# A change to a kernel

A Trainium2 kernel in raw Bass. Each change is traced through the code before it is run; then its result is given, and at the end why.

## The inputs

From the reference program:

~~~python
D_MODEL = 1024
BATCH = 1
SEQ = 256
DEPTH = 2
D_MIX = 2 * D_MODEL
SSD_WIDTH = D_MIX // 2
SSD_HEAD_DIM = 64
SSD_HEADS = SSD_WIDTH // SSD_HEAD_DIM
SSD_GROUPS = 2
SSD_STATE = 64
SSD_CONV = 4
SSD_CHUNK = 128
D_XBC = SSD_WIDTH + 2 * SSD_GROUPS * SSD_STATE
D_SSD_IN = SSD_WIDTH + D_XBC + SSD_HEADS
MLSTM_WIDTH = D_MIX // 4
MLSTM_HEAD_DIM = 128
MLSTM_HEADS = MLSTM_WIDTH // MLSTM_HEAD_DIM
MLSTM_CONV = 4
MLSTM_CHUNK = 128
D_MLSTM_IN = 2 * MLSTM_WIDTH + 2 * MLSTM_HEADS
RWKV_WIDTH = D_MIX // 4
RWKV_HEAD_DIM = 64
RWKV_HEADS = RWKV_WIDTH // RWKV_HEAD_DIM
RWKV_DECAY_RANK = 64
RWKV_AAA_RANK = 64
RWKV_GATE_RANK = 128
D_RWKV_IN = 3 * RWKV_WIDTH + RWKV_DECAY_RANK + RWKV_AAA_RANK + RWKV_GATE_RANK
D_IN = D_SSD_IN + D_MLSTM_IN + D_RWKV_IN
D_FF = 2816
FFN_HALF = 0.5
EPS = 1e-6
RWKV_GN_EPS = 64e-5
_first_inputs = first_inputs
_narrow_inputs = first_inputs
CTX_LEN = 256
GRID_W = 64
N_MIXERS = 2
FFN_DIM = 2816
N_FOURIER_GROUPS = 4
RET_HEADS = 4
N_MOD = 9
def setup_inputs(seed=0):
    out = dict(first_inputs(seed))
    for name, value in second_inputs(seed + 1).items():
        if name != "x":
            out[name + "_2"] = value
    return out
def setup_inputs(seed=0):
    import zlib
    import numpy as np
    out = dict(_drawn_inputs(seed))
    spreads = {}
    factors = {'ctx_2': 7.327,
     'c_ctx_2': 6.366,
     'ada_b_2': 8.0,
     'norm_g_2': 8.0,
     'final_g_2': 7.871,
     'four_b_2': 64.0,
     'ret_decay_2': 7.111}
    for name, (base, spread) in spreads.items():
        noise = np.random.default_rng([zlib.crc32(name.encode()), seed]).standard_normal(out[name].shape)
        drawn = base * np.exp(spread * noise) if base else spread * noise
        out[name] = jnp.asarray(drawn.astype(out[name].dtype))
    for name, factor in factors.items():
        out[name] = (out[name] * factor).astype(out[name].dtype)
    return out
~~~

## The kernel

This version passes the check below. Parts that the changes do not touch are left out, as marked.

~~~python
from contextlib import ExitStack
import numpy as np
import concourse.bass as bass
from concourse import mybir
F32 = mybir.dt.float32
F32R = mybir.dt.float32r
ALU = mybir.AluOpType
ACT = mybir.ActivationFunctionType
AX = mybir.AxisListType.X
P = 128
DECAY = float(np.exp(-0.5))
COLS1 = [("n1", 8), ("nm", 8), ("n2", 8), ("cw", 56), ("cb", 14), ("sn", 8), ("mn", 4), ("mu", 14),
# ... lines 13 to 17 left out
ROWS = 27648
# ... lines 19 to 22 left out
        self.sem, self.n, self.at, self.counting = sem, 0, {}, True
# ... lines 24 to 26 left out
    def mark(self, *key):
        line = self.line
        line.n += 1
        if line.counting:
            line.at[(self.who, *key)] = line.at[(self.who, "end")] = line.n
        return line.sem, 1
    def __getitem__(self, key):
        key = (self.who, *key) if isinstance(key, tuple) else (self.who, key)
# ... lines 35 to 37 left out
class Loads:
    def __init__(self, sem, count=1):
        self.sem, self.all = sem, (sem, 16 * count)
    def mark(self):
        return self.sem, 16
# ... lines 43 to 49 left out
        self.eng, self.chained, self.seen, self.before = eng or Counting(), chained, {}, None
        self.counting = eng is None
    def wait_ge(self, sem, n):
        if n > self.seen.get(sem.name, 0):
            self.seen[sem.name] = n
            if not self.counting:
                self.eng.wait_ge(sem, n)
# ... lines 57 to 60 left out
    def mark(self, part, *key):
        inc = part.mark(*key)
        self.before = part.line.sem, part.line.n
        return inc
def mm(p, o, l, r, start=True, stop=True):
    return p().matmul(o, l, r, start=start, stop=stop, skip_group_check=True)
def mm3(p, o, wh, wl, xh, xl, start, stop):
    mm(p, o, wh, xh, start, False)
    mm(p, o, wh, xl, False, False)
    return mm(p, o, wl, xh, False, stop)
def bc(a, n):
    return a.unsqueeze(1).broadcast_to([a.shape[0], n, a.shape[1]])
def bl(a, n):
    return a.unsqueeze(2).broadcast_to([a.shape[0], a.shape[1], n])
def v256(b):
    return b[:, :].rearrange("p (a b) -> p a b", b=256)
# ... lines 77 to 80 left out
def half(c):
    return slice((c % 2) * 256, (c % 2) * 256 + 256)
# ... lines 83 to 85 left out
    def take(self, name, *shape, dt=F32):
        t = self.nc.alloc_sbuf_tensor_at(self.name + name, [P, *shape], dt, offset=self.at)
        self.at += (4 * int(np.prod(shape)) + 31) // 32 * 32
        assert self.at <= END
        return t[tuple(ALL for _ in range(len(shape) + 1))]
# ... lines 91 to 96 left out
        self.nc, self.A, self.ctx = nc, A, ctx
# ... lines 98 to 102 left out
        self.far = at[3]
# ... lines 104 to 110 left out
        self.rows = m.take("rows", 120)
        self.mods = m.take("mods", 2, 72, 2)
        self.sil = m.take("sil", 8, 2)
        self.st = m.take("st", 512)
# ... lines 115 to 117 left out
        self.ps = [ctx.enter_context(nc.psum_tensor(f"ps{i}", [P, 512], F32)) for i in range(8)]
# ... lines 119 to 132 left out
    def sem(self, name):
        return self.ctx.enter_context(self.nc.semaphore("s_" + name))
    def line(self, kind, engine):
        key = f"{kind}_{engine}"
        if key not in self.lines:
# ... lines 138 to 143 left out
    def area(self, his=2):
        return Map(self.nc, self.free + (8192 if his == 3 else 0))
# ... lines 146 to 179 left out
        first = 0
# ... lines 181 to 209 left out
        _, _, _, _, i, count, _ = self.tiles[r]
# ... lines 211 to 218 left out
        s, n, r, width, _ = self.weights[w]
        before = self.hislot[w][1]
# ... lines 221 to 225 left out
        s, n, r, width, _ = self.weights[w]
# ... lines 227 to 230 left out
        for src, width, s, _, i, _, before in self.tiles:
# ... lines 232 to 245 left out
        for pos, which in enumerate(self.order):
# ... lines 247 to 256 left out
    def __init__(self, K, kind, who, after=()):
        self.K, self.after, self.tiles, self.mine, self.last_of = K, after, {}, [], {}
        self.pe, self.ac, self.dv, self.po = (Part(K.line(kind, e), who) for e in ("pe", "act", "dve", "pool"))
# ... lines 260 to 264 left out
    def ready(self, p, n):
        w = self.mine[n]
        p.wait_ge(*self.K.wdv[w])
        return self.K.high(w), self.K.low(w)
    def tensor(self, p):
        for _ in range(self.phases):
# ... lines 271 to 276 left out
        self.x, self.first, self.late = Loads(K.sem("x")), Loads(K.sem("first"), 2), Loads(K.sem("late"), 4)
    def sync(self, sp):
        K, A = self.K, self.K.A
# ... lines 280 to 289 left out
        K, A = self.K, self.K.A
# ... lines 291 to 316 left out
        self.banks = []
    def vector(self, v):
        K, acc = self.K, self.K.acc
# ... lines 320 to 342 left out
        K, l, c = self.K, t // 18, 4 * (t % 18)
# ... lines 344 to 348 left out
        K = self.K
# ... lines 350 to 373 left out
    def __init__(self, K, who, before, rows, hs, xs, o, scale, bias=None, mod=None, turn=None):
        super().__init__(K, "norm", who)
        self.before, self.rows, self.hs, self.scale, self.bias, self.mod = before, rows, hs, scale, bias, mod
# ... lines 377 to 381 left out
    def ready(self, e, c):
        e.wait_ge(*self.dv["lo", c * len(self.pairs) // 8])
# ... lines 384 to 393 left out
        K = self.K
        for _ in self.rows:
# ... lines 396 to 409 left out
        halves = [slice(0, 512), slice(512, 1024)]
# ... lines 411 to 462 left out
        K, at = self.K, 8 * (3 * j + 1)
# ... lines 464 to 480 left out
        self.l, self.j, self.rows, self.phases, self.half = l, j, 2 * n, 2 * n + 1, half
        self.gb, self.dg, self.bank = gb, dg, bank
    def vector(self, v):
        K = self.K
# ... lines 485 to 521 left out
        self.gates, self.rows, self.rot = gates, rows, rot
# ... lines 523 to 528 left out
        v().tensor_tensor(x, x, o, ALU.add).then_inc(*v.mark(s.dv, "add", k, t, h))
# ... lines 530 to 534 left out
        self.rows = rows
# ... lines 536 to 544 left out
class Ffn(Stage):
    def __init__(self, K, who, norm, finish, gu, down, parts, nt, rot, hf):
        super().__init__(K, "ffn", who)
        self.norm, self.finish, self.parts, self.nt = norm, finish, parts, nt
        self.his, self.places = (3, 8) if nt == 2 else (2, 7)
        self.rot, self.hf, self.tail, self.loads = rot, hf, nt, ()
# ... lines 551 to 568 left out
        ps = self.K.ps
# ... lines 570 to 580 left out
        K, nt, N, hs, hf = self.K, self.nt, 128 * self.nt, self.norm.hs, self.hf
# ... lines 582 to 636 left out
    def scalar(self, a):
        N = 128 * self.nt
# ... lines 639 to 663 left out
    def vector(self, v):
        N = 128 * self.nt
        self.enter(v)
        J = 0
# ... lines 668 to 689 left out
    def __init__(self, K, who, before, gain, junk, src, result=None, ctx=None):
        super().__init__(K, "rows", who)
        self.before, self.gain, self.junk, self.src, self.result, self.ctx = before, gain, junk, src, result, ctx
# ... lines 693 to 702 left out
        K = self.K
# ... lines 704 to 718 left out
        K = self.K
# ... lines 720 to 746 left out
        far = Map(K.nc, K.far)
        self.xc, self.dg = far.take(who + "xc", 14, 256), far.take(who + "dg", 2, 24)
        assert far.at <= K.far + 2 * 8192
        self.yT = m.take(who + "yT", 16, 256)
        out = m.over(who + "out")
        self.ys = out.split("ys", 16, 256)
        first = m.at
# ... lines 754 to 769 left out
        self.S = scan.take("S", 4, 4, 64)
# ... lines 771 to 783 left out
    wh, wl = (w.rearrange("p (k n) -> p k n", k=8) for w in s.ready(p, n))
# ... lines 785 to 795 left out
        self.l, self.M, self.norm = l, M, norm
# ... lines 797 to 806 left out
        A, l, small = self.K.A, self.l, self.M.small
# ... lines 808 to 812 left out
        K = self.K
# ... lines 814 to 825 left out
        K, us = self.K, self.M.us
# ... lines 827 to 837 left out
class Prep(Stage):
# ... lines 839 to 841 left out
        self.l, self.M = l, M
# ... lines 843 to 848 left out
    def tensor(self, p):
        K, M, ps = self.K, self.M, self.K.ps
        t1, A, D = M.t[1], self.ac, self.dv
# ... lines 852 to 890 left out
        M, (q, T), b = self.M, divmod(n, 2), self.K.ps[n % 4]
# ... lines 892 to 900 left out
    def scalar(self, a):
        K, M, l, ps = self.K, self.M, self.l, self.K.ps
        t0, t1, t2, t3 = M.t
# ... lines 904 to 922 left out
        a().activation(M.sgw, M.sgw, ACT.Exp, scale=-DECAY).then_inc(*a.mark(self.ac, "before"))
# ... lines 924 to 926 left out
        a().activation(t2, M.cwb, ACT.Exp, scale=DECAY).then_inc(*a.mark(self.ac, "grow"))
        a.wait_ge(*self.pe["rk", 3])
        a.wait_ge(*self.dv["d4"])
        a().activation(t3, M.be, ACT.Exp, scale=DECAY).then_inc(*a.mark(self.ac, "rest"))
        a().activation(M.Wc.rearrange("p c a -> p (c a)").unsqueeze(2), cw4[:, :, 63:64], ACT.Exp,
                       scale=-DECAY).then_inc(*a.mark(self.ac, "Wc"))
        a().activation(M.cwb, M.cwb, ACT.Exp, scale=-DECAY).then_inc(*a.mark(self.ac, "fall"))
# ... lines 934 to 937 left out
    def vector(self, v):
        K, M, l, ps = self.K, self.M, self.l, self.K.ps
        t0, t1, t2, t3 = M.t
# ... lines 941 to 943 left out
        D = self.dv
        self.enter(v)
        for c in range(4):
            v().tensor_scalar(t0[:, c, :], k_[:, c, :], K.col(l, "kk", c), None, ALU.mult).then_inc(*v.mark(D, "kk", c))
# ... lines 948 to 997 left out
class Inv(Stage):
# ... lines 999 to 1001 left out
        self.M = M
    def tensor(self, p):
        K, M, ps = self.K, self.M, self.K.ps
        E, D, A, G = self.pe, self.dv, self.ac, self.po
        self.enter(p)
        for T in range(2):
# ... lines 1008 to 1065 left out
            for i in range(2):
# ... lines 1067 to 1071 left out
                for h in range(8):
                    c, j = divmod(h, 2)
                    hs, os = slice(h * 64, (h + 1) * 64), slice(64 * j, 64 * j + 64)
# ... lines 1075 to 1080 left out
    def scalar(self, a):
        K, M, ps = self.K, self.M, self.K.ps
        self.enter(a)
        for T in range(2):
# ... lines 1085 to 1091 left out
            for q in range(2):
                a.wait_ge(*self.pe["nT", T, q])
                a().activation(M.nT[:, T * 8 + 4 * q:T * 8 + 4 * q + 4, :], v128(ps[1 + q]), ACT.Copy,
                               scale=-1.0).then_inc(*a.mark(self.ac, "nT", T, q))
            a.wait_ge(*self.pe["nTT", T])
            a().activation(M.nTT[:, :, T * 128:T * 128 + 128], v128(ps[3]), ACT.Copy,
                           scale=-1.0).then_inc(*a.mark(self.ac, "nTT", T))
# ... lines 1099 to 1101 left out
        K, M, ps, D = self.K, self.M, self.K.ps, self.dv
# ... lines 1103 to 1150 left out
        K, M, G = self.K, self.M, self.po
# ... lines 1152 to 1173 left out
class Scan(Stage):
# ... lines 1175 to 1177 left out
        self.l, self.M = l, M
        self.mu, self.va = (K.st[:, at:at + 16].rearrange("p (j a) -> p j a", j=2) for at in (16, 32))
    def tensor(self, p):
        K, M, ps, E, D = self.K, self.M, self.K.ps, self.pe, self.dv
        S = M.S
# ... lines 1183 to 1202 left out
        for j in range(2):
            js = slice(64 * j, 64 * j + 64)
            b = ps[2 + j]
            for T in range(2):
                for c in range(4):
                    u = T * 8 + 2 * c + j
                    rg = slice((T * 4 + c) * 64, (T * 4 + c + 1) * 64)
# ... lines 1210 to 1231 left out
        M, l = self.M, self.l
# ... lines 1233 to 1235 left out
        for _ in range(3):
# ... lines 1237 to 1244 left out
    def gpsimd(self, g):
        self.enter(g)
        for _ in range(6):
            yield
        for j in range(2):
            va = self.va[:, j, :]
# ... lines 1251 to 1257 left out
        v().tensor_reduce(self.va[:, j, :], Ybj[:, :, j, :], AX, ALU.add).then_inc(*v.mark(self.dv, "va", j))
    def vector(self, v):
        K, M, l, ps, E, D = self.K, self.M, self.l, self.K.ps, self.pe, self.dv
        S = M.S
# ... lines 1262 to 1301 left out
class Rest(Stage):
# ... lines 1303 to 1305 left out
        self.M, self.norm, self.prep = M, norm, prep
# ... lines 1307 to 1313 left out
    def tensor(self, p):
        K, M, E, hx = self.K, self.M, self.pe, self.M.hx
        for q in range(7):
            wh, wl = (w.rearrange("p (k n) -> p k n", k=8) for w in self.ready(p, q))
# ... lines 1318 to 1329 left out
        wh, wl = (w.rearrange("p (k n) -> p k n", k=8) for w in self.ready(p, 7))
# ... lines 1331 to 1340 left out
        for q in range(3):
            p.wait_ge(*(self.ev.ac["n", 0, 1] if q == 2 else self.ev.dv["conv", 13 if q else 11]))
            p.wait_ge(*self.ev.ac["dg"])
            for kh in range(2):
                n = 8 + 2 * q + kh
                wh, wl = (w.rearrange("p (k n) -> p k n", k=4) for w in self.ready(p, n))
                for T in range(2):
                    c = slice(T * 128, (T + 1) * 128)
                    for k in range(4):
                        kk = 4 * kh + k
# ... lines 1351 to 1355 left out
class RestOut(Stage):
# ... lines 1357 to 1359 left out
        self.l, self.M, self.rest, self.inv = l, M, rest, inv
        rest.ev = self
    def scalar(self, a):
        K, M, E = self.K, self.M, self.rest.pe
# ... lines 1364 to 1386 left out
    def vector(self, v):
        K, M, D = self.K, self.M, self.dv
        for c in range(14):
# ... lines 1390 to 1398 left out
            for s in range(1, 4):
                key = ("conv", c) if s == 3 else ("tap", c, s)
# ... lines 1401 to 1403 left out
        for _ in range(11):
# ... lines 1405 to 1426 left out
        a().activation(t, t, ACT.Exp, scale=-1.0).then_inc(*a.mark(self.ac, "exp"))
        a().activation(t, t, ACT.Ln, bias=1.0).then_inc(*a.mark(self.ac, "ln"))
class Ssd(Turned):
    phases = 17
    def __init__(self, K, l, M, scan, proj):
        super().__init__(K, "ssd", f"ssd{l}", [scan, proj])
        self.l, self.M, self.proj = l, M, proj
        st = K.st
# ... lines 1435 to 1439 left out
        K, M, ps, E, D, A = self.K, self.M, self.K.ps, self.pe, self.dv, self.ac
# ... lines 1441 to 1504 left out
        M = self.M
# ... lines 1506 to 1508 left out
    def scalar(self, a):
        K, M, ps, E, D, A = self.K, self.M, self.K.ps, self.pe, self.dv, self.ac
# ... lines 1511 to 1530 left out
        a().activation(M.Ss, ps[0][:, :], ACT.Copy).then_inc(*a.mark(A, "ss"))
# ... lines 1532 to 1539 left out
        for i, y in enumerate(self.groups):
            a().activation(M.Xt[:, 0, 0:512], y, ACT.Square, accum_out=self.gm[:, i:i + 1]).then_inc(*a.mark(A, "sq", i))
        yield
        yield
    def decay(self, a, n):
        a.wait_ge(*self.dv["dec", n])
        x = self.M.Ms[n % 3]
        a().activation(x, x, ACT.Exp).then_inc(*a.mark(self.ac, "dec", n))
    def vector(self, v):
        K, M, ps, E, D, A = self.K, self.M, self.K.ps, self.pe, self.dv, self.ac
# ... lines 1550 to 1554 left out
        v().tensor_scalar(self.nA, self.nA, -1.0, None, ALU.mult).then_inc(*v.mark(D, "A"))
        v.wait_ge(*self.proj.ac["dg"])
        v().tensor_tensor(two(self.dt), M.dg[:, :, 0:16], bc(K.rows[:, R0:R0 + 16], 2), ALU.add).then_inc(*v.mark(D, "raw"))
# ... lines 1558 to 1560 left out
        v().tensor_tensor(two(self.ad), two(self.dt), bc(self.nA, 2), ALU.mult).then_inc(*v.mark(D, "ad"))
# ... lines 1562 to 1574 left out
        for n in range(8):
# ... lines 1576 to 1583 left out
            v().tensor_tensor(x, x, bc(M.cb[:, g, T, :], 4), ALU.mult).then_inc(*v.mark(D, "M", n))
# ... lines 1585 to 1602 left out
    def segments(self, v, n):
        K, M, T, g, q = self.K, self.M, n // 4, n // 2 % 2, n % 2
# ... lines 1605 to 1607 left out
        for m in range(4):
            h = 16 * T + 8 * g + 4 * q + m
            key = ("dec", n) if m == 3 else ("seg", n, m)
            v().scalar_tensor_tensor(out=M.Ms[n % 3][:, m, :], in0=K.ps[1 + n % 2][:, m * 128:(m + 1) * 128],
                                     scalar=self.nac[:, h:h + 1], in1=K.negT, op0=ALU.add,
                                     op1=ALU.add).then_inc(*v.mark(self.dv, *key))
# ... lines 1614 to 1621 left out
    def gpsimd(self, g):
# ... lines 1623 to 1634 left out
        g.wait_ge(*self.ac["sq", 3])
        g().tensor_scalar(self.gm, self.gm, 1.0 / 512, 1e-6, ALU.mult, ALU.add).then_inc(*g.mark(self.po, "ms"))
        g().tensor_tensor(self.gm, self.gm, K.st[:, 500:501].broadcast_to([P, 4]), ALU.pow).then_inc(*g.mark(self.po, "r"))
        yield
        yield
class Mlstm(Turned):
# ... lines 1641 to 1657 left out
    def tensor(self, p):
# ... lines 1659 to 1663 left out
        for n in range(4):
# ... lines 1665 to 1667 left out
            x.then_inc(*p.mark(E, "qk", n))
            yield
        p.wait_ge(*A["qk", 0])
# ... lines 1671 to 1674 left out
        for T in range(2):
            p.wait_ge(*A["qk", 1 + T])
# ... lines 1677 to 1680 left out
        p.wait_ge(*D["lf"])
        p.wait_ge(*A["qk", 3])
        for T in range(2):
            mm(p, ps[7][:, 4 * T:4 * T + 4], K.tri, self.lf[:, 4 * T:4 * T + 4])
        mm(p, ps[7][:, 8:12], K.ones, self.lf[:, 0:4]).then_inc(*p.mark(E, "sum"))
# ... lines 1686 to 1740 left out
    def scalar(self, a):
# ... lines 1742 to 1744 left out
        for n in range(4):
            i, q = divmod(n, 2)
            a.wait_ge(*E["qk", n])
            a().activation((self.qT, self.kT)[i][:, 2 * q:2 * q + 2, :], v256(ps[4 + n]), ACT.Copy,
                           scale=(1.0, sc)[i]).then_inc(*a.mark(A, "qk", n))
            yield
        a.wait_ge(*E["kt"])
        a().activation(M.kt, v128(ps[4]), ACT.Copy, scale=sc).then_inc(*a.mark(A, "kt"))
        yield
        for T in range(2):
            a.wait_ge(*E["v", T])
            a().activation(self.vt[:, T, :, :], v128(ps[5 + T]), ACT.Copy).then_inc(*a.mark(A, "v", T))
# ... lines 1757 to 1760 left out
        a().activation(self.wend, self.wend, ACT.Exp).then_inc(*a.mark(A, "wend"))
# ... lines 1762 to 1764 left out
        a().activation(self.wi, self.wi, ACT.Exp).then_inc(*a.mark(A, "wi"))
        a().activation(self.em, self.nmt, ACT.Exp).then_inc(*a.mark(A, "em"))
        yield
        for T in range(2):
            for h in range(4):
                x = self.Dm[T][:, h, :]
                a().activation(x, x, ACT.Exp, bias=self.nmt[:, 4 * T + h:4 * T + h + 1]).then_inc(*a.mark(A, "w", T, h))
        yield
        a.wait_ge(*E["Cs"])
        a().activation(self.Cs, v128(ps[6]), ACT.Copy).then_inc(*a.mark(A, "Cs"))
        a.wait_ge(*E["nv"])
        a().activation(M.nv, ps[7][:, 0:4], ACT.Copy).then_inc(*a.mark(A, "nv"))
        yield
        for T in range(2):
            yield
            a.wait_ge(*E["pt", T])
            a().activation(M.PT[T], v128(ps[4 if T else 5]), ACT.Copy).then_inc(*a.mark(A, "pt", T))
# ... lines 1782 to 1789 left out
        for i, x in enumerate(self.rows):
            a().activation(self.Dm[0][:, 0, :], x, ACT.Square, accum_out=self.gm[:, i:i + 1]).then_inc(*a.mark(A, "sq", i))
        yield
        yield
    def vector(self, v):
# ... lines 1795 to 1797 left out
        li, lf, bcu, mi, il, bend, mpv, wend, t4 = (self.li, self.lf, self.bcu, self.mi, self.il, self.bend, self.mpv,
# ... lines 1799 to 1804 left out
        v().tensor_tensor(self.g8, M.dg[:, :, 16:24], bc(K.rows[:, R0 + 48:R0 + 56], 2), ALU.add).then_inc(*v.mark(D, "g"))
        v().tensor_copy(two(li), self.g8[:, :, 0:4]).then_inc(*v.mark(D, "li"))
        v().tensor_scalar(two(lf), self.g8[:, :, 4:8], -1.0, None, ALU.mult).then_inc(*v.mark(D, "raw"))
# ... lines 1808 to 1810 left out
        v().tensor_copy(self.nl, lf).then_inc(*v.mark(D, "nl"))
        v().tensor_scalar(lf, lf, -1.0, None, ALU.mult).then_inc(*v.mark(D, "lf"))
# ... lines 1813 to 1873 left out
    def gpsimd(self, g):
# ... lines 1875 to 1877 left out
        g.wait_ge(*self.ac["sq", 7])
# ... lines 1879 to 1883 left out
class Out(Stage):
# ... lines 1885 to 1893 left out
    def tensor(self, p):
# ... lines 1895 to 1897 left out
        for q in range(7):
            parts = [(q + i, c) for i in range(2 if q == 6 else 1) for c in range(2)]
            order = [(a, t) for t in range(2) for a in parts] if q == 6 else [(a, t) for a in parts for t in range(2)]
            for at, ((n, chunk), t) in enumerate(order):
                wh, wl = (w.rearrange("p (c n) -> p c n", n=1024)[:, chunk, :] for w in self.ready(p, n))
# ... lines 1903 to 1916 left out
    def scalar(self, a):
        self.enter(a)
        for i in range(4):
            s = slice(4 * i, 4 * i + 4)
            a().activation(self.ys[0][:, s, :], self.yT[:, s, :], ACT.Copy).then_inc(*a.mark(self.ac, "ys", i))
# ... lines 1922 to 1946 left out
class Fourier(Stage):
    his, phases, places, tail = 2, 15, 7, 4
    def __init__(self, K, who, before, l, rows, finish):
# ... lines 1950 to 1956 left out
        self.first, self.second = Loads(K.sem("four_first")), Loads(K.sem("four_second"), 2)
# ... lines 1958 to 1968 left out
    def tensor(self, p):
# ... lines 1970 to 1972 left out
        for s in range(2):
            for i in range(24):
# ... lines 1975 to 1984 left out
                elif i < 16:
                    t, g = divmod(i - 8, 4)
                    p.wait_ge(*self.first.all)
# ... lines 1988 to 2006 left out
        for q in range(4):
            wh, wl = (w.rearrange("p (c n) -> p c n", n=1024) for w in self.ready(p, q))
# ... lines 2009 to 2023 left out
    def scalar(self, a):
        K, E, A, l = self.K, self.pe, self.ac, self.l
        a().dma_start(self.d1, K.A["c_dft1"]).then_inc(*self.first.mark())
        self.norm_act(a, 0)
        yield
        for s in range(2):
            for i in range(24):
# ... lines 2031 to 2039 left out
                elif 8 <= i < 16 and not self.mine_dve(n):
                    t, g = divmod(i - 8, 4)
                    a.wait_ge(*E["use", n])
                    a().activation(self.Z[:, t, g, :], self.bank(n)[:, :], ACT.Copy).then_inc(*a.mark(A, "e", n))
                elif i >= 16:
                    c = i - 16
                    a.wait_ge(*self.dv["e", n])
                    a().activation(self.fs[0][:, c, s * 256:(s + 1) * 256], self.rot[:, c % 2, :],
                                   ACT.Copy).then_inc(*a.mark(A, "hi", s, c))
# ... lines 2049 to 2055 left out
    def norm_act(self, a, s):
        for t in range(2):
            for h in range(2):
                c = slice(512 * h, 512 * h + 512)
                self.before.row(a, 2 * s + t, h)
                a().activation(self.xs[s][:, t, c], self.rows[2 * s + t][:, c], ACT.Square, scale=1.0 / 32,
                               accum_out=self.ms[:, t, h:h + 1]).then_inc(*a.mark(self.ac, "sq", s, t, h))
        for t in range(2):
            a.wait_ge(*self.po["r", s, t])
            a().activation(self.xs[s][:, t, 512:1024], self.rows[2 * s + t][:, 512:1024], ACT.Copy,
                           scale=self.r[:, t:t + 1]).then_inc(*a.mark(self.ac, "xs", s, t))
# ... lines 2067 to 2105 left out
    def norm_dve(self, v, s):
        for t in range(2):
            v.wait_ge(*self.ac["sq", s, t, 1])
# ... lines 2109 to 2114 left out
    def gpsimd(self, g):
        for i in range(9):
            if i in (0, 3):
                s = i // 3
                for t in range(2):
                    r = self.r[:, t:t + 1]
                    g.wait_ge(*self.dv["ms", s, t])
                    g().tensor_tensor(r, r, self.K.st[:, 500:501], ALU.pow).then_inc(*g.mark(self.po, "r", s, t))
            if i < 8:
                yield
        for _ in range(7):
            yield
class Ret(Stage):
    his, phases, places = 2, 26, 6
# ... lines 2129 to 2145 stand in the diff
                if n < 24:
# ... lines 2147 to 2222 stand in the diff
            if h < 3:
                self.project(p, h + 1, 1)
            p.wait_ge(*D["yn", h, 1])
            for q in range(2):
                for m in range(2):
                    for t in range(2):
                        c = 2 * q + m
                        x = p().transpose(ps[4 + q][:, (2 * m + t) * 128:(2 * m + t + 1) * 128],
                                          self.y[:, t, c * 128:(c + 1) * 128], K.ident)
                x.then_inc(*p.mark(E, "turn", h, q))
            yield
# ... lines 2234 to 2283 stand in the diff
                               ACT.Copy).then_inc(*a.mark(A, "yT", h, q))
# ... lines 2285 to 2291 stand in the diff
        yield
# ... lines 2293 to 2337 stand in the diff
        self.enter(g)
# ... lines 2339 to 2349 stand in the diff
    filled = [0]
    def put(name, stage):
        stages[name], stage.key = stage, name
        return stage
    def run(s):
        order.append(s.key)
    def fill(n=1):
        for _ in range(n):
            if filled[0] < Ada.phases:
                filled[0] += 1
                run(K.ada)
    def fill_slot():
        if filled[0] % 2:
            fill()
# ... lines 2364 to 2367 left out
    def ffn(s, gates=()):
        gates = list(gates)
        for k, count in enumerate(s.parts):
# ... lines 2371 to 2390 left out
    def first(l, which, before, since=()):
# ... lines 2392 to 2461 left out
    def half_ffn(l, j, nt, parts, rows, before, xs, o, hs, gb, rot, fin, hf, spare, turn=None):
        name, N = f"half{l}{j}", 128 * nt
        gb, dg = K.at(gb, name + "gb", nt // 2, 1024), K.at(gb + 2048 * nt, name + "dg", 4, 128)
        hs = [Map(K.nc, K.free + at).take(f"{name}hs{i}", 8, N, dt=F32R) for i, at in enumerate(hs)]
# ... lines 2466 to 2489 left out
    norm, gates, half = half_ffn(0, 0, 4, [11, 11], both, rows1, ROWS, ROWS + 16384, (0, 72704), 16384, 93184, 89088,
# ... lines 2491 to 2502 left out
    norm, gates, half = half_ffn(0, 2, 4, [11, 11], both, four, 0, 16384, (45056, 61440), 90112, 77824, 83968, (0, 22528),
# ... lines 2504 to 2508 left out
    norm, gates, half = half_ffn(1, 0, 4, [11, 11], both, before, 45056, 61440, (0, 16384), 90112, 32768, 38912,
# ... lines 2510 to 2512 left out
    yT, hs = K.at(8192, "retyT", 16, 256), K.split(24576, "reths", 8, 512)
# ... lines 2514 to 2516 left out
    ret = put("ret", Ret(K, "ret", norm, yT, ct, m))
# ... lines 2518 to 2530 left out
    norm, gates, half = half_ffn(1, 2, 2, [22], K.xa, rout, 8192, 16384, (53248, 61440), 69632, 79872, 75776, (8192, 30720),
# ... lines 2532 to 2541 left out
def build(nc, A, out):
    with ExitStack() as ctx:
# ... lines 2544 to 2552 left out
        def _(eng):
# ... lines 2554 to 2558 left out
        def _(eng):
            program(K, "pe", eng)
        @block.scalar
        def _(eng):
            program(K, "ac", eng)
        @block.vector
        def _(eng):
            program(K, "dv", eng)
        @block.gpsimd
        def _(eng):
# ... lines 2569 to 2572 left out
def constants():
    f = np.float32
    i = np.arange(128)
    a, b = np.meshgrid(i, i, indexing="ij")
    ch = a // 64 == b // 64
    def level(n):
        h = n // 2
        return ((a // n == b // n) & (a % n < h) & (b % n >= h)).astype(f)
    m = dict(ident=np.eye(128), tri=a <= b, ones=np.ones((128, 128)), negT=np.where(a <= b, 0, -1e30),
             neg=np.where(b <= a, 0, -1e30), bones=ch, l2=level(2).T, l2t=level(2), l4=level(4), l8=level(8),
             l16=level(16), l32=level(32), l64=level(64), i2=np.hstack([np.eye(128)[:, :64] + np.eye(128)[:, 64:]] * 2))
    c = {"c_msk": np.stack([np.asarray(m[n], f) for n in MASKS], 1)}
    strict, incl = (ch & (a < b)).astype(f), (ch & (a <= b)).astype(f)
    c["c_mask2"] = np.stack([strict, incl], 1)
    c["c_scan"] = np.broadcast_to((np.arange(256) % 64 != 0).astype(f), (128, 256)).copy()
    n = np.arange(256)
    ang = 2 * np.pi * ((n[:, None] * n[None, :]) % 256) / 256
    C, S = np.cos(ang), np.sin(ang)
    d1 = np.concatenate([C, S], 1).astype(f)
    d2 = (np.concatenate([C, -S], 1) / 256).astype(f)
    c["c_dft1"] = d1.reshape(2, 128, 512).transpose(1, 0, 2).copy()
    c["c_dft2"] = d2.reshape(2, 128, 512).transpose(1, 0, 2).copy()
    inv = (f(10000.0) ** (-np.arange(64, dtype=f) / f(64))).astype(f)
# ... lines 2596 to 2608 stand in the diff
    d = {}
    def tiles(w, n):
        m = w.shape[1] // n
        return np.ascontiguousarray(w.reshape(8, 128, m, n).transpose(2, 1, 0, 3)).reshape(m, 128, 8 * n)
    def gate_up(g, u):
        w = np.stack([g.reshape(8, 128, 22, 128), u.reshape(8, 128, 22, 128)])
        return np.ascontiguousarray(w.transpose(3, 2, 1, 0, 4)).reshape(22, 128, 2048)
    def halves(w):
        m = w.shape[1] // 512
        return np.ascontiguousarray(w.reshape(2, 4, 128, m, 512).transpose(3, 0, 2, 1, 4)).reshape(m, 2, 128, 2048)
    for k in (1, 2):
        w = x[f"ffn{k}_w_gate_up"]
        d[f"ffn{k}_w_gate_up"] = np.stack([gate_up(w[l][:, :2816], w[l][:, 2816:]) for l in range(2)])
        d[f"ffn{k}_w_down"] = x[f"ffn{k}_w_down"]
    g, u = x["ffn_w_gate_2"], x["ffn_w_up_2"]
    d["ffn_gu_2"] = np.stack([np.stack([gate_up(g[l, j], u[l, j]) for j in range(2)]) for l in range(2)])
# ... lines 2625 to 2629 left out
    d["w_in_t"] = np.stack([tiles(w[l][:, t_cols], 256) for l in range(2)])
    d["w_in_n"] = np.stack([halves(w[l][:, n_cols]) for l in range(2)])
    d["w_in_s"] = np.stack([tiles(w[l][:, s_cols], 24)[0] for l in range(2)])
    d["ada_w_2"] = np.stack([halves(x["ada_w_2"][l]) for l in range(2)])
# ... lines 2634 to 2637 left out
    d["ret_w_in_2"] = halves(np.concatenate(cat, 1))
# ... lines 2639 to 2642 left out
    for l in range(2):
        cw = np.concatenate([x["ssd_conv_w"][l], x["mlstm_conv_w"][l]], 1)
        cw = cw.reshape(4, 14, 128).transpose(2, 1, 0).reshape(128, 56)
        cb = np.concatenate([x["ssd_conv_b"][l], x["mlstm_conv_b"][l]])
        one = {"n1": x["ffn1_norm"][l], "nm": x["mix_norm"][l], "n2": x["ffn2_norm"][l], "cb": cb,
               "sn": x["ssd_norm"][l], "mn": x["mlstm_norm"][l], "mu": x["rwkv_shift_mu"][l], "w0": x["rwkv_w0"][l],
               "a0": x["rwkv_a0"][l], "kk": x["rwkv_k_k"][l], "ka": x["rwkv_k_a"][l],
# ... lines 2650 to 2674 left out
~~~

## The check

Each version is built for the chip and then run in the instruction-level simulator with its race detector on. The run must end, and the outputs must be finite and agree with the reference within bounds. A version can fail by a data race, a semaphore race, a deadlock, NaN or inf, wrong values, a read of memory that it has not written, or a refusal by the build. The simulator fills memory that was never written with NaN and refuses most reads of bytes that still belong to an earlier tile.

## Change 1, to the kernel above

~~~diff
--- before.py
+++ after.py
@@ -2129,17 +2129,15 @@
     def __init__(self, K, who, norm, yT, ct, m):
         super().__init__(K, "ret", who, [norm])
         self.norm, self.yT = norm, yT
-        first = K.area()
-        self.cs, self.cr, self.ex = first.take("rcs", 2, 256), first.take("rcr", 2, 256), first.take("rex", 4)
-        self.Dc = m.take("rDc", 4, 2, 256)
-        self.qk, self.qr, self.t1 = (m.take(n, 2, 2, 256) for n in ("rqk", "rqr", "rt1"))
-        self.kc, self.kfb = m.take("rkc", 2, 256), m.take("rkfb", 2, 2, 256)
-        self.v, self.g, self.S = m.take("rv", 2, 2, 512), m.take("rg", 2, 512), m.take("rS", 2, 2, 512)
-        self.MD, self.Mb = m.take("rMD", 2, 256), m.take("rMb", 2, 256)
+        self.cs = K.area().take("rcs", 2, 256)
+        self.far, self.which = m.take("rfar", 2, 4, 256), m.take("rwhich", 2, 2, 256)
+        self.qk, self.qr, self.t1 = m.take("rqk", 3, 2, 256), m.take("rqr", 2, 2, 256), m.take("rt1", 2, 2, 256)
+        self.v, self.g, self.junk = m.take("rv", 4, 512), m.take("rg", 2, 512), m.take("rjunk", 512)
+        self.M, self.Mb, self.w = m.take("rM", 4, 256), m.take("rMb", 4, 256), m.take("rw", 4, 256)
         self.y = ct.rearrange("p a b -> p (a b)")[:, 0:1024].rearrange("p (a b) -> p a b", b=512)
-        self.lg, self.dc = K.rows[:, 112:120], K.st[:, 280:284]
+        self.lg = K.rows[:, 112:120]
         self.mu, self.va = K.st[:, 284:286], K.st[:, 286:288]
-        self.loads = Loads(K.sem("ret"), 4)
+        self.loads = Loads(K.sem("ret"), 3)
         for h in range(5):
             for i in range(6):
                 n, ph = 6 * h + i, 6 * h + i if i < 2 or h == 4 else 2 + 6 * h + i - 2
@@ -2147,76 +2145,63 @@
                     self.tiles[n] = [(K.A["ret_w_in_2"][n // 2, n % 2], 2048)]
     def project(self, p, h, kh):
         K, hs = self.K, self.norm.hs
-        ba, bk = K.ps[0:2], K.ps[2]
         wh, wl = (w.rearrange("p (k n) -> p k n", k=4) for w in self.ready(p, 6 * h + kh))
-        for a in range(2):
-            for m in range(2):
-                for k in range(4):
-                    n0, kk = a * 256 + m * 128, 4 * kh + k
-                    if h == 0:
-                        self.norm.ready(p, kk)
-                    mm3(p, ba[a][:, m * 256:(m + 1) * 256], wh[:, k, n0:n0 + 128], wl[:, k, n0:n0 + 128],
-                        hs[0][:, kk, 0:256], hs[1][:, kk, 0:256], kk == 0 and m == 0, kk == 7)
-        if h == 0:
-            self.norm.ready(p, 7)
-        for t in range(2):
+        for m in range(2):
             for k in range(4):
-                kk, c = 4 * kh + k, slice(256 + t * 128, 384 + t * 128)
-                x = mm3(p, bk[:, t * 256:(t + 1) * 256], hs[0][:, kk, c], hs[1][:, kk, c], wh[:, k, 256:512],
-                        wl[:, k, 256:512], kk == 0 and t == 0, kk == 7)
+                n0, kk = m * 128, 4 * kh + k
+                if h == 0:
+                    self.norm.ready(p, kk)
+                mm3(p, K.ps[0][:, m * 256:(m + 1) * 256], wh[:, k, n0:n0 + 128], wl[:, k, n0:n0 + 128],
+                    hs[0][:, kk, 0:256], hs[1][:, kk, 0:256], kk == 0 and m == 0, kk == 7)
+        for m in range(2):
+            for k in range(4):
+                n0, kk = 256 + m * 128, 4 * kh + k
+                x = mm3(p, K.ps[1 + m][:, :], wh[:, k, n0:n0 + 128], wl[:, k, n0:n0 + 128], hs[0][:, kk, :],
+                        hs[1][:, kk, :], kk == 0, kk == 7)
         x.then_inc(*p.mark(self.pe, "tile", 6 * h + kh))
+    def halves(self, p, h, kh, first, banks):
+        K, hs, D, A, n = self.K, self.norm.hs, self.dv, self.ac, 6 * h + first + kh
+        wh, wl = (w.rearrange("p (k n) -> p k n", k=4) for w in self.ready(p, n))
+        for t, b in enumerate(banks):
+            if kh == 0 and first == 2 and h:
+                p.wait_ge(*(A["g", h - 1, 1], A["yT", h - 1, 0], A["yT", h - 1, 1], D["y", h - 1, 1])[t])
+            if kh == 0 and first == 4 and t:
+                p.wait_ge(*A["v", h, 0])
+            if kh == 0 and first == 4 and h and t == 0:
+                p.wait_ge(*A["g", h - 1, 0])
+            c = slice(t * 128, (t + 1) * 128)
+            for k in range(4):
+                kk = 4 * kh + k
+                x = mm3(p, K.ps[b][:, :], hs[0][:, kk, c], hs[1][:, kk, c], wh[:, k, :], wl[:, k, :], kk == 0, kk == 7)
+        x.then_inc(*p.mark(self.pe, "tile", n))
     def tensor(self, p):
-        K, ps, E, D, A, hs = self.K, self.K.ps, self.pe, self.dv, self.ac, self.norm.hs
+        K, ps, E, D, A = self.K, self.K.ps, self.pe, self.dv, self.ac
         for kh in range(2):
             self.project(p, 0, kh)
             yield
         for h in range(4):
-            for vg in range(2):
-                banks = (3, 4, 5, 6) if vg == 0 else (7, 3)
-                for kh in range(2):
-                    n = 6 * h + 2 + 2 * vg + kh
-                    wh, wl = (w.rearrange("p (k n) -> p k n", k=4) for w in self.ready(p, n))
-                    for t, b in enumerate(banks):
-                        if kh == 0 and vg == 0 and h:
-                            p.wait_ge(*(D["y", h - 1, 1], A["yT", h - 1, 0], A["yT", h - 1, 1], D["y", h - 1, 0])[t])
-                        if kh == 0 and vg and t:
-                            p.wait_ge(*A["v", h, 0])
-                        if kh == 0 and vg and h and t == 0:
-                            p.wait_ge(*A["g", h - 1, 0])
-                        c = slice(t * 128, (t + 1) * 128)
-                        for k in range(4):
-                            kk = 4 * kh + k
-                            x = mm3(p, ps[b][:, :], hs[0][:, kk, c], hs[1][:, kk, c], wh[:, k, :], wl[:, k, :], kk == 0,
-                                    kk == 7)
-                    x.then_inc(*p.mark(E, "tile", n))
-                    yield
-            p.wait_ge(*D["kfb", h])
+            for kh in range(2):
+                self.halves(p, h, kh, 2, (3, 4, 5, 6))
+                yield
+            p.wait_ge(*A["qk", h, 2])
+            p.wait_ge(*D["rope", h])
+            for tj in range(4):
+                keys, c = self.qr[:, 1] if tj < 2 else self.qk[:, 2], slice(tj % 2 * 128, tj % 2 * 128 + 128)
+                for m in range(2):
+                    x = mm(p, ps[tj // 2][:, half(tj)], keys[:, m, c], self.qr[:, 0, m, :], m == 0, m == 1)
+                if tj % 2:
+                    x.then_inc(*p.mark(E, "w", h, tj // 2))
+            self.halves(p, h, 0, 4, (7, 3))
+            yield
             p.wait_ge(*A["v", h, 3])
-            p.wait_ge(*A["kc", h])
-            for i in range(4):
-                d, m = divmod(i, 2)
-                for t in range(2):
-                    x = mm(p, ps[(0, 1, 2, 4)[i]][:, :], self.kfb[:, d, t, m * 128:(m + 1) * 128], self.v[:, 1, t, :],
-                           t == 0, t == 1)
-                x.then_inc(*p.mark(E, "S", h, i))
-            p.wait_ge(*D["qd", h, 1])
-            for tj in range(2):
-                for m in range(2):
-                    x = mm(p, ps[5][:, tj * 256:(tj + 1) * 256], self.qr[:, 1, m, tj * 128:(tj + 1) * 128],
-                           self.qr[:, 0, m, :], m == 0, m == 1)
-            x.then_inc(*p.mark(E, "P", h))
-            p.wait_ge(*A["S", h, 3])
-            p.wait_ge(*A["g", h, 1])
-            p.wait_ge(*D["P", h])
             for t in range(2):
-                s = slice(t * 128, (t + 1) * 128)
-                b = ps[3 if t else 6]
-                for d in range(2):
-                    for m in range(2):
-                        mm(p, b[:, :], self.t1[:, d, m, s], self.S[:, d, m, :], (d, m) == (0, 0), False)
-                for tj in range(2):
-                    x = mm(p, b[:, :], self.kc[:, tj, s], self.v[:, 0, tj, :], False, tj == 1)
+                for tj in range(4):
+                    if t == 0 and tj % 2 == 0:
+                        p.wait_ge(*D["w", h, tj // 2])
+                    x = mm(p, ps[5 + t][:, :], self.w[:, tj, t * 128:(t + 1) * 128], self.v[:, tj, :], tj == 0, tj == 3)
                 x.then_inc(*p.mark(E, "y", h, t))
+            self.halves(p, h, 1, 4, (7, 3))
+            yield
             if h < 3:
                 self.project(p, h + 1, 0)
             yield
@@ -2234,50 +2219,40 @@
     def scalar(self, a):
         K, ps, E, D, A, C = self.K, self.K.ps, self.pe, self.dv, self.ac, self.K.A
         self.enter(a)
-        a().dma_start(self.Dc, C["c_ret"]).then_inc(*self.loads.mark())
+        a().dma_start(self.far, C["c_far"]).then_inc(*self.loads.mark())
+        a().dma_start(self.which, C["c_which"]).then_inc(*self.loads.mark())
         a().activation(self.lg, self.lg, ACT.Abs).then_inc(*a.mark(A, "lg"))
         yield
         a.wait_ge(*E["tile", 0])
         a().dma_start(self.cs, C["c_rope"]).then_inc(*self.loads.mark())
-        a().dma_start(self.cr, C["c_row"].broadcast_to([P, 512]).rearrange("p (a b) -> p a b", a=2)).then_inc(*self.loads.mark())
-        a().dma_start(self.ex, C["c_col"]).then_inc(*self.loads.mark())
         yield
         a.wait_ge(*self.loads.all)
         a.wait_ge(*D["lg"])
         for h in range(4):
-            lf, lb = self.lg[:, h:h + 1], self.lg[:, 4 + h:5 + h]
+            a.wait_ge(*E["tile", 6 * h + 1])
+            a().activation(self.qk[:, 0], v256(ps[0]), ACT.Copy).then_inc(*a.mark(A, "qk", h, 0))
+            for m in range(2):
+                a().activation(self.qk[:, 1:3, m, :], v256(ps[1 + m]), ACT.Copy,
+                               scale=0.0625).then_inc(*a.mark(A, "qk", h, 1 + m))
             if h:
-                a.wait_ge(*D["P", h - 1])
-            a().activation(self.MD, self.Dc[:, 0], ACT.Exp, scale=lf).then_inc(*a.mark(A, "MD", h))
-            a().activation(self.Mb, self.Dc[:, 1], ACT.Exp, scale=lb).then_inc(*a.mark(A, "Mb", h))
-            a().activation(self.dc[:, 0:2], self.ex[:, 0:2], ACT.Exp, scale=lf).then_inc(*a.mark(A, "dc", h, 0))
-            a().activation(self.dc[:, 2:4], self.ex[:, 2:4], ACT.Exp, scale=lb).then_inc(*a.mark(A, "dc", h, 1))
-            a.wait_ge(*E["tile", 6 * h + 1])
-            for i in range(2):
-                a().activation(self.qk[:, i], v256(ps[i]), ACT.Copy, scale=(1.0, 0.0625)[i]).then_inc(*a.mark(A, "qk", h, i))
-            a().activation(self.kc, v256(ps[2]), ACT.Copy, scale=0.0625).then_inc(*a.mark(A, "kc", h))
-            yield
-            a.wait_ge(*D["rope", h])
-            a().activation(self.qk[:, 0, 0, :], self.cr[:, 0, :], ACT.Exp, scale=lf).then_inc(*a.mark(A, "rw", h, 0))
-            a().activation(self.qk[:, 0, 1, :], self.cr[:, 1, :], ACT.Exp, scale=lb).then_inc(*a.mark(A, "rw", h, 1))
+                a.wait_ge(*D["w", h - 1, 1])
+            a().activation(self.M, self.far[:, 0], ACT.Exp, scale=self.lg[:, h:h + 1]).then_inc(*a.mark(A, "M", h))
+            a().activation(self.Mb, self.far[:, 1], ACT.Exp, scale=self.lg[:, 4 + h:5 + h]).then_inc(*a.mark(A, "Mb", h))
+            yield
             a.wait_ge(*E["tile", 6 * h + 3])
             for t in range(4):
-                a().activation(self.v[:, t // 2, t % 2, :], ps[3 + t][:, :], ACT.Copy).then_inc(*a.mark(A, "v", h, t))
-            yield
-            yield
+                a().activation(self.v[:, t, :], ps[3 + t][:, :], ACT.Copy).then_inc(*a.mark(A, "v", h, t))
+            yield
+            yield
+            for t in range(2):
+                a.wait_ge(*D["yc", h, t])
+                a().activation(self.junk, self.y[:, t, :], ACT.Square,
+                               accum_out=self.va[:, t:t + 1]).then_inc(*a.mark(A, "sq", h, t))
             a.wait_ge(*E["tile", 6 * h + 5])
             for t in range(2):
                 a().activation(self.g[:, t, :], ps[3 if t else 7][:, :], ACT.Silu).then_inc(*a.mark(A, "g", h, t))
             yield
-            for i in range(4):
-                d, m = divmod(i, 2)
-                a.wait_ge(*E["S", h, i])
-                a().activation(self.S[:, d, m, :], ps[(0, 1, 2, 4)[i]][:, :], ACT.Copy).then_inc(*a.mark(A, "S", h, i))
-            yield
-            a.wait_ge(*D["yc", h, 1])
-            for t in range(2):
-                a().activation(self.S[:, 0, 0, :], self.y[:, t, :], ACT.Square,
-                               accum_out=self.va[:, t:t + 1]).then_inc(*a.mark(A, "sq", h, t))
+            yield
             for q in range(2):
                 a.wait_ge(*E["turn", h, q])
                 a().activation(self.yT[:, 4 * h + 2 * q:4 * h + 2 * q + 2, :], v256(ps[4 + q]),
@@ -2285,7 +2260,7 @@
             yield
     def vector(self, v):
         K, ps, E, D, A = self.K, self.K.ps, self.pe, self.dv, self.ac
-        qk, qr, t1, y = self.qk, self.qr, self.t1, self.y
+        qk, qr, t1, y = self.qk[:, 0:2], self.qr, self.t1, self.y
         self.enter(v)
         v.wait_ge(*A["lg"])
         v().tensor_scalar(self.lg, self.lg, -1.0, None, ALU.mult).then_inc(*v.mark(D, "lg"))
@@ -2293,45 +2268,40 @@
         yield
         v.wait_ge(*self.loads.all)
         for h in range(4):
-            v.wait_ge(*A["Mb", h])
-            v().tensor_tensor(self.MD, self.MD, self.Dc[:, 2], ALU.mult).then_inc(*v.mark(D, "MD", h))
-            v().tensor_tensor(self.Mb, self.Mb, self.Dc[:, 3], ALU.mult).then_inc(*v.mark(D, "Mb", h))
-            v().tensor_tensor(self.MD, self.MD, self.Mb, ALU.add).then_inc(*v.mark(D, "M", h))
-            v.wait_ge(*A["kc", h])
-            for m in range(2):
-                for d in range(2):
-                    key = ("kfb", h) if (m, d) == (1, 1) else ("kfb", h, m, d)
-                    v().tensor_scalar(self.kfb[:, d, m, :], self.kc[:, m, :], self.dc[:, 2 * d + m:2 * d + m + 1], None,
-                                      ALU.mult).then_inc(*v.mark(D, *key))
             c2, s2 = bc(self.cs[:, 0, :], 2), bc(self.cs[:, 1, :], 2)
+            v.wait_ge(*A["qk", h, 2])
             v().tensor_tensor(qr[:, :, 0, :], qk[:, :, 0, :], c2, ALU.mult).then_inc(*v.mark(D, "rope", h, 0))
             v().tensor_tensor(t1[:, :, 0, :], qk[:, :, 1, :], s2, ALU.mult).then_inc(*v.mark(D, "rope", h, 1))
             v().tensor_tensor(qr[:, :, 0, :], qr[:, :, 0, :], t1[:, :, 0, :], ALU.subtract).then_inc(*v.mark(D, "rope", h, 2))
             v().tensor_tensor(qr[:, :, 1, :], qk[:, :, 1, :], c2, ALU.mult).then_inc(*v.mark(D, "rope", h, 3))
             v().tensor_tensor(t1[:, :, 0, :], qk[:, :, 0, :], s2, ALU.mult).then_inc(*v.mark(D, "rope", h, 4))
             v().tensor_tensor(qr[:, :, 1, :], qr[:, :, 1, :], t1[:, :, 0, :], ALU.add).then_inc(*v.mark(D, "rope", h))
-            yield
-            v.wait_ge(*A["rw", h, 1])
-            for d in range(2):
-                v().tensor_tensor(t1[:, d], qr[:, 0], bc(qk[:, 0, d, :], 2), ALU.mult).then_inc(*v.mark(D, "qd", h, d))
-            yield
-            yield
-            yield
-            v.wait_ge(*E["P", h])
-            v().tensor_tensor(self.kc, v256(ps[5]), self.MD, ALU.mult).then_inc(*v.mark(D, "P", h))
+            v.wait_ge(*A["Mb", h])
+            v().tensor_tensor(self.M[:, 0:2], self.M[:, 0:2], self.which[:, 0], ALU.mult).then_inc(*v.mark(D, "Mf", h))
+            v().tensor_tensor(self.Mb[:, 0:2], self.Mb[:, 0:2], self.which[:, 1], ALU.mult).then_inc(*v.mark(D, "Mb", h))
+            v().tensor_tensor(self.M, self.M, self.Mb, ALU.add).then_inc(*v.mark(D, "M", h))
+            yield
+            yield
+            for q in range(2):
+                v.wait_ge(*E["w", h, q])
+                v().tensor_tensor(self.w[:, 2 * q:2 * q + 2], v256(ps[q]), self.M[:, 2 * q:2 * q + 2],
+                                  ALU.mult).then_inc(*v.mark(D, "w", h, q))
+            yield
             for t in range(2):
                 v.wait_ge(*E["y", h, t])
-                v().tensor_copy(y[:, t, :], ps[3 if t else 6][:, :]).then_inc(*v.mark(D, "y", h, t))
-            yield
+                v().tensor_copy(y[:, t, :], ps[5 + t][:, :]).then_inc(*v.mark(D, "y", h, t))
             v().tensor_reduce(self.mu, y, AX, ALU.add).then_inc(*v.mark(D, "sum", h))
             v().tensor_scalar(self.mu, self.mu, 1.0 / 512, None, ALU.mult).then_inc(*v.mark(D, "mu", h))
             for t in range(2):
                 v().tensor_scalar(y[:, t, :], y[:, t, :], self.mu[:, t:t + 1], None,
                                   ALU.subtract).then_inc(*v.mark(D, "yc", h, t))
+            yield
             v.wait_ge(*self.po["r", h])
             for t in range(2):
+                v.wait_ge(*A["g", h, t])
                 v().scalar_tensor_tensor(out=y[:, t, :], in0=y[:, t, :], scalar=self.va[:, t:t + 1], in1=self.g[:, t, :],
                                          op0=ALU.mult, op1=ALU.mult).then_inc(*v.mark(D, "yn", h, t))
+            yield
             yield
     def gpsimd(self, g):
         va = self.va
@@ -2339,11 +2309,12 @@
         yield
         yield
         for h in range(4):
-            for _ in range(5):
+            for _ in range(4):
                 yield
             g.wait_ge(*self.ac["sq", h, 1])
             g().tensor_scalar(va, va, 1.0 / 512, 1e-6, ALU.mult, ALU.add).then_inc(*g.mark(self.po, "ms", h))
             g().tensor_tensor(va, va, self.K.st[:, 500:501].broadcast_to([P, 2]), ALU.pow).then_inc(*g.mark(self.po, "r", h))
+            yield
             yield
 def network(K):
     A, order, stages = K.A, K.order, K.stages
@@ -2596,13 +2567,11 @@
     row, colm = (n // 64).astype(f), (n % 64).astype(f)
     g = np.concatenate([row[:, None] * inv, colm[:, None] * inv], 1).astype(f)
     c["c_rope"] = np.stack([np.cos(g).T, np.sin(g).T], 1).astype(f)
-    j = np.arange(256)
-    dif = (j[None, :] - j[:, None])
-    t = np.stack([np.maximum(dif, 0), np.maximum(-dif, 0), dif >= 0, dif <= 0]).astype(f)
-    c["c_ret"] = t.reshape(4, 2, 128, 256).transpose(2, 0, 1, 3).copy()
-    c["c_row"] = np.concatenate([j + 1, 256 - j]).astype(f)[None, :]
-    p = np.arange(128)
-    c["c_col"] = np.stack([255 - p, 127 - p, p, p + 128], 1).astype(f)
+    dif = n[None, :] - n[:, None]
+    t = np.stack([np.concatenate([np.maximum(dif, 0), 256 + dif]), np.concatenate([np.maximum(-dif, 0), 256 - dif])])
+    c["c_far"] = t.astype(f).reshape(2, 4, 128, 256).transpose(2, 0, 1, 3).copy()
+    t = np.stack([dif >= 0, dif <= 0]).astype(f)
+    c["c_which"] = t.reshape(2, 2, 128, 256).transpose(2, 0, 1, 3).copy()
     return c
 def layout(x):
     col = lambda a: np.ascontiguousarray(a).reshape(-1, 128).T
~~~

### Trace

1. The diff, hunk by hunk.
 - `Ret.__init__`: drops `cr, ex, Dc, kc, kfb, S, MD`; adds `far` [2,4,256], `which` [2,2,256], `junk` and `w` [4,256]. `qk` becomes three blocks, `v` [4,512], `M` and `Mb` [4,256]; Loads count goes 4 to 3.
 - `project`: q into bank 0; k for all 512 columns into banks 1 and 2; the extra `self.norm.ready(p, 7)` goes.
 - `halves`: banks (3,4,5,6) for v, (7,3) for the gate. `tensor`: scores in banks 0 and 1, y in banks 5 and 6.
 - `scalar`, `vector`, `gpsimd`: new keys and yield places.
 - `constants`: `c_far` and `c_which` replace `c_ret`, `c_row`, `c_col`.

2. Yields against `phases` = 26.
 - Tensor: 2, then per head 2 (v), 1, 1, 1 (project h+1,0), 1 (turn) = 6, so 26.
 - Scalar: 2, then after M, after v, one empty, after g, one empty, after yT = 6.
 - Vector: 2 (one is old line 2292), then 2, 1, 1, 2 = 6. Gpsimd: 4+2 = 6.
 - All give 26. Tiles keep their phases: 6h+2 and 6h+3 in `halves(...,2,...)`, 6h+4 and 6h+5 in `halves(...,4,...)`, and the next head's pair in phases 6h+6 and 6h+7.

3. Space in `m`. Old: 8192+3·4096+2048+4096+8192+4096+8192+2048+2048 = 51200 bytes. New: 8192+4096+6144+4096+4096+8192+4096+2048+3·4096 = 53248. Growth is 2048 bytes. The base of `m` and its neighbours are in left-out lines, so the total cannot be formed. The `which` DMA starts straight after `enter`, at m+8192, where `qk` used to be written later. The body of `enter` is left out.

4. Loads. `far`, `which` and `cs` each increment by 16, giving 48; `Loads(K.sem("ret"), 3)` waits for 48. All three must finish, so no partial count can satisfy the wait. `cs` still waits on `E["tile", 0]`.

5. Banks 0 to 2. Does a score write hit unread q or k? PE waits `A["qk", h, 2]`, the last of three copies on an in-order chain, and `D["rope", h]`. Scores tj=0,1 fill bank 0 and tj=2,3 fill bank 1. The second start in a bank clears the bits of a finished group, not its data (PSUM page of the Trainium skill), so the first half stays. Vector reads bank 0 only after `E["w", h, 0]`, when PE has moved to bank 1. `project(h+1, 0)` rewrites 0 to 2 after PE has waited `D["w", h, 1]`. In `project`, bank 0 starts once at kk=0,m=0; m=1 finds clear bits and overwrites. Banks 1 and 2 each start at kk=0. This closes.

6. Banks 3 to 7, middle head h=1. Bank 3 (v) waits `A["g", 0, 1]`; bank 4 waits yT 0,0; bank 5 waits yT 0,1; bank 6 waits `D["y", 0, 1]`: each names its last reader. Bank 7 waits `A["g", 0, 0]`; bank 3 for the gate waits `A["v", 1, 0]`. y in banks 5 and 6 follows `A["v", h, 3]`. The gate groups in 7 and 3 stay open across y, in other banks, so no bits are lost. Turns into 4 and 5 follow `D["yn", h, 1]`, after both y copies. At h=0 the four v waits are skipped as before. At h=3 no projection follows.

7. SBUF reuse.
 - `M` and `Mb`: overwritten after `D["w", h-1, 1]`, the mark of `M`'s last reader, which comes after `Mb`'s.
 - `qk`: overwritten after tile 6h+1, which PE reaches after the previous scores and after waiting rope.
 - `qr`: rewritten after vector has waited `E["w", h-1, 1]`. `w`: rewritten after `E["y", h-1, 1]`.
 - `v`: copied after tile 6h+3, later on PE than the old y products.
 - `g`: rewritten after scalar has waited turn h-1, which follows yn. Vector now waits `A["g", h, t]`, needed because g comes after the squares.
 - `y`: the square waits yc for its own t; normalisation waits `po["r"]`, which waits sq 1. `va` is reused only after the turns. `junk` has only scalar writers on the chained queue.

8. Can phase 5 lock? Scalar waits yc; yc needs PE y; y needs D w and A v from earlier phases. Only afterwards does PE run tile 6h+5, for which scalar waits after the squares. PE phase 4 waits g of head h-1, from that head's phase 5. Gpsimd waits sq in phase 6, and vector waits r in phase 6. No printed cycle appears. The weight splitting is left out; y needs no tile of its own phase, so splits done in phase order do not close one.

9. Values. `dif` is query minus key. Old forward context weight: (i+1)+(255−j) = 256+i−j, now `256 + dif`. Backward: (256−i)+j = `256 - dif`. Own keys keep both masks, diagonal counted twice as before. `which` touches `[:, 0:2]` only, so context blocks add both decays. Distances are at least 0 and `lg` is negative, so Exp does not overflow. Context keys are unroped, the query is roped, k has 0.0625: as before. `c_far` reshapes 512 rows to 4 blocks of 128; blocks 2 and 3 meet `v[:, 2:4]`, the context columns.

10. Shapes. `qk[:, 1:3, m, :]` is [P,2,256], matching `v256(ps[1 + m])`. Each k matmul writes 512 fp32 columns, one bank. VectorE takes one PSUM input in the w product. The score and y products read fp32 SBUF tiles. All are legal.

11. The dropped `self.norm.ready(p, 7)` at h=0. Old bank 2 was first written after `lo` of chunk 7; now banks 1 and 2 are written after `ready(3)`. Are hs columns 256:512 of chunks 0 to 3 there? `ready` waits `["lo", c * len(self.pairs) // 8]`; with 8 pairs this is one per chunk, with 4 one per two chunks, which, with 8 pairs, fits a pair being all 512 columns of a chunk. On that reading the data is ready, and kh=1 waits 4 to 7 itself. Might bank 2 still hold a late norm turn that is being read? The norm's bank choice and pair order are in left-out lines, so this stays open: no printed line shows a conflict and none excludes it.

12. Weighing. Every new wait chain in print closes, and the algebra agrees with the old factored form. The riskiest new access is the first write of bank 2 (and the first read of context columns) behind `self.norm.ready(p, kk)` with kk up to 3; the per-chunk form of `ready` closes the data side only. Next come the 2048 extra bytes and the early `which` load. A failure would most likely be a race at one of these places. The forecast is a pass, with that reserve.

Verdict before the run: it passes the check (chance of passing: 69 in 100).

### Result

The version failed with a data race.

~~~text
PsumBankConflict: PSUM bank conflict (core 0): PE WRITE(ps2) and the earlier DVE READ(ps2) both use PSUM bank 2, partitions 0-31, and nothing orders them: the earlier instruction is DVE instruction #2369 and engine PE is only synchronized with DVE instructions through #2366.
Prior Instruction I-29789 : DVE TensorScalarPtr wait:S[s_norm_dve]>=167 out=[dt.float32@retno_278_set:[[1536, 128], [1, 256]]] in=[dt.float32@ps2_set:[[512, 128], [1, 256]], dt.float32@st_75_set+268:[[512, 128], [1, 1]], dt.float32@mods_73_set+204:[[288, 128], [1, 1]]] op0=AluOpType.mult reverse0=False op1=AluOpType.add reverse1=False apply_transpose=False is_tensor_scalar_addr=False is_scalar_tensor_tensor=False is_tensor_tensor_scan=False negate_second_output=False  update:S[s_norm_dve]++1
Current Instruction I-16853 :  PE Matmult out=[dt.float32@ps2_set:[[512, 128], [1, 512]]] in=[dt.float32r@reths_h_275_set:[[4096, 128], [1, 512]], dt.float32r@rethi_291_set+384:[[2048, 128], [1, 128]]] start_tensor_calc=True stop_tensor_calc=False tile_size=(128, 128) tile_position=(0, 0) 
~~~

## Trying a fix

Step 11 left this open. DVE instruction #2369, the norm's read of `ps2`, is unordered with PE, synchronized only through #2366: `ready` stops at chunk 3. The dropped `self.norm.ready(p, 7)` set it off and must precede bank 2's first write. Later banks follow it; no printed place repeats the slip.

~~~diff
--- before.py
+++ after.py
@@ -2154,4 +2154,6 @@
                 mm3(p, K.ps[0][:, m * 256:(m + 1) * 256], wh[:, k, n0:n0 + 128], wl[:, k, n0:n0 + 128],
                     hs[0][:, kk, 0:256], hs[1][:, kk, 0:256], kk == 0 and m == 0, kk == 7)
+        if h == 0:
+            self.norm.ready(p, 7)
         for m in range(2):
             for k in range(4):
~~~

The wait stands where the passing kernel had it, after bank 0's products of the same phase and before bank 2, so it likely covers DVE #2369 and closes no new cycle. Bank 1 only starts later than before. Tile sizes and counts stay the same. The build got past the space assertion, but a race on the 2048 extra bytes or the early `which` load may still have been hidden; that keeps some doubt. Chance of passing: 84 in 100.

The patched version passed the check.

The run confirms that the restored wait orders bank 2, and no second fault showed; the patched version was not run on a chip. It cures the fault. "The wait stands where the passing kernel had it" is not exact: there it followed banks 0 and 1, here it also precedes bank 1. "Likely covers" rested on left-out lines.

## Why change 1 failed

Two engines that use one PSUM bank on the same partitions need an order between their accesses, whatever data the later one reads; this is the check's rule in its message. Before the change, the wait for chunk 7 ahead of `bk`'s first write gave that order.

The results can be wrong on a chip too. The Trainium skill's PSUM page says that a TensorE write and a VectorE read of one bank and quadrant at once raise `PSUM_COLLISION`, and that colliding readers mostly get wrong data.

The trace in hindsight. Step 11 found the place and asked the right question: "Might bank 2 still hold a late norm turn that is being read?" It then left it open with "no printed line shows a conflict and none excludes it", and step 12 forecast a pass.

The removed lines gave the hint. With kh=0 the matmuls read chunks 0 to 3 only, and the loop for `ba` has already waited for them. A wait for chunk 7 ahead of `bk` brings no operand of that tile, which points to the bank as its use. Bank 1 already started behind `ready(3)` in the passing kernel, so only bank 2 lost a guard; the patched version holds both banks behind it.

Step 5 is also too wide: "This closes" covers reuse inside `Ret`, but it never names the previous stage as last reader of banks 0 to 2 at h=0. The space sums of step 3 and the six yields per head of step 2 recount correctly.

To carry over. When a change drops a wait for a later chunk than the following matmuls read, treat that wait as a possible guard on the PSUM bank they write, and find the previous stage's last reader of that bank before the first head's write.
